# A change to a kernel

A Trainium2 kernel in Tile. Each change is traced through the code before it is run; then its result is given, and at the end why.

## The inputs

From the reference program:

~~~python
D_MODEL = 1024
BATCH = 1
SEQ = 512
DEPTH = 2
DEC_BATCH = 8
DEC_SEQ = 16
PAST_LEN = 256
CHUNK = 64
N_PREV_CHUNKS = 8
WINDOW = N_PREV_CHUNKS * CHUNK
BAND = (N_PREV_CHUNKS + 1) * CHUNK
N_HEADS = 8
HEAD_DIM = 64
ATTN_W = N_HEADS * HEAD_DIM
CONV_W = 512
CONV_K = 3
REL_CLIP = 128
N_REL = 2 * REL_CLIP + 1
D_FF = 2816
EPS = 1e-6
NEG_INF = -1e30
IN_COLS = 3 * CONV_W + 3 * ATTN_W + 2 * D_MODEL
kernel_name = "hybrid_shortconv_chunkband_macaron_step"
_drawn_inputs = setup_inputs
def setup_inputs(seed: int = 0) -> dict:
    key = jax.random.key(seed)
    ks = jax.random.split(key, 24)
    f32 = jnp.float32
    kv_rows = min(WINDOW, PAST_LEN)
    def nrm(k, shape, scale):
        return jax.random.normal(k, shape, f32) * scale
    def gain(k, shape):
        return 1.0 + 0.02 * jax.random.normal(k, shape, f32)
    return {
        "x_prompt": nrm(ks[0], (BATCH, SEQ, D_MODEL), 1.0),
        "x_sample": nrm(ks[1], (DEC_BATCH, DEC_SEQ, D_MODEL), 1.0),
        "cache_k": nrm(ks[2], (DEPTH, DEC_BATCH, kv_rows, N_HEADS, HEAD_DIM), 1.0),
        "cache_v": nrm(ks[3], (DEPTH, DEC_BATCH, kv_rows, N_HEADS, HEAD_DIM), 1.0),
        "state_conv": nrm(ks[4], (DEPTH, DEC_BATCH, CONV_K - 1, CONV_W), 1.0),
        "norm_ffn1": gain(ks[5], (DEPTH, D_MODEL)),
        "w_ffn1_gu": nrm(ks[6], (DEPTH, D_MODEL, 2 * D_FF), D_MODEL ** -0.5),
        "w_ffn1_down": nrm(ks[7], (DEPTH, D_FF, D_MODEL), D_FF ** -0.5),
        "norm_mix": gain(ks[8], (DEPTH, D_MODEL)),
        "w_in": nrm(ks[9], (DEPTH, D_MODEL, IN_COLS), D_MODEL ** -0.5),
        "b_gate": nrm(ks[10], (DEPTH, 2 * D_MODEL), 0.02),
        "w_conv": nrm(ks[11], (DEPTH, CONV_K, CONV_W), CONV_K ** -0.5),
        "rel_bias": nrm(ks[12], (DEPTH, N_HEADS, N_REL), 0.1),
        "w_conv_out": nrm(ks[13], (DEPTH, CONV_W, D_MODEL), CONV_W ** -0.5),
        "w_attn_out": nrm(ks[14], (DEPTH, ATTN_W, D_MODEL), ATTN_W ** -0.5),
        "w_o": nrm(ks[15], (DEPTH, D_MODEL, D_MODEL), D_MODEL ** -0.5),
        "norm_ffn2": gain(ks[16], (DEPTH, D_MODEL)),
        "w_ffn2_gu": nrm(ks[17], (DEPTH, D_MODEL, 2 * D_FF), D_MODEL ** -0.5),
        "w_ffn2_down": nrm(ks[18], (DEPTH, D_FF, D_MODEL), D_FF ** -0.5),
        "norm_final": gain(ks[19], (D_MODEL,)),
    }
def setup_inputs(seed=0):
    import zlib
    import numpy as np
    out = dict(_drawn_inputs(seed))
    spreads = {}
    factors = {'norm_ffn1': 3.304,
     'b_gate': 29.241,
     'rel_bias': 20.466,
     'norm_ffn2': 5.412,
     'norm_final': 8.049}
    for name, (base, spread) in spreads.items():
        noise = np.random.default_rng([zlib.crc32(name.encode()), seed]).standard_normal(out[name].shape)
        drawn = base * np.exp(spread * noise) if base else spread * noise
        out[name] = __import__('jax').numpy.asarray(drawn.astype(out[name].dtype))
    for name, factor in factors.items():
        out[name] = (out[name] * factor).astype(out[name].dtype)
    return out
~~~

## The kernel

This version passes the check below. Parts that the changes do not touch are left out, as marked.

~~~python
from contextlib import ExitStack
import numpy as np
import concourse.bass as bass
import concourse.tile as tile
from concourse import mybir
from concourse._compat import with_exitstack
from concourse.masks import make_identity
F32 = mybir.dt.float32
F32R = mybir.dt.float32r
AF = mybir.ActivationFunctionType
ALU = mybir.AluOpType
PSUM = bass.MemoryType.PSUM
# ... lines 13 to 16 left out
NB = 8
TS = 16
T = SEQ + NB * TS
HT = T // 2
# ... lines 21 to 26 left out
KT = D // P
# ... lines 28 to 54 left out
    at = 0
# ... lines 56 to 60 left out
    at, n = chunk_at(name, j)
    return n == 4 and at >= FFNS[name][1] and at + n < FT
def ffn_order(name):
    chunks, plain = FFNS[name]
    out, held, j0 = [], [], 0
    for n in chunks:
        ms = list(range(KT)) if held else []
        step = max(2, -(-KT // n))
        for j in range(j0, j0 + n):
            out.append(("std" if j < plain else "gu", j))
            if ms and by_seven(name, held[0]):
                while ms and (j - j0 in ROWS or j == j0 + n - 1):
                    out.append(("rows", (ms[:4], held)))
                    ms = ms[4:]
                    if j < j0 + n - 1:
                        break
            elif ms:
                out.append(("down", [(m, held) for m in ms[:step]]))
                ms = ms[step:]
        held = list(range(j0, j0 + n))
# ... lines 81 to 100 left out
        held = 0
# ... lines 102 to 121 left out
        held = 0
# ... lines 123 to 137 left out
def trunk(ctx: ExitStack, tc: tile.TileContext, xin, wst, small, pbias, samplebias, kcache, vcache,
# ... lines 139 to 144 left out
    wp = ctx.enter_context(tc.tile_pool(name="wp", bufs=3))
    tp = ctx.enter_context(tc.tile_pool(name="tp", bufs=4))
# ... lines 147 to 164 left out
        return tp.tile([P, UW], F32, tag="t", name=name)[:, :T]
# ... lines 166 to 176 left out
    assert len(fourth) == wst.shape[0]
    raws, ready = [], []
    sums, pool, spool = {}, [None], [None]
    def load(i):
        while len(raws) <= i:
# ... lines 182 to 185 left out
                raw = wp.tile([P, CH], F32, tag="raw", name=f"raw{n}", bufs=3)
# ... lines 187 to 227 left out
    def prep(i):
        if i < len(ready) or i >= len(slabs):
            return
        assert i == len(ready)
        parts = source(i)
        hi = wp.tile([P, CH], F32R, tag="whi", name=f"whi{i}", bufs=3)
        lo = wp.tile([P, CH], F32R, tag="wlo", name=f"wlo{i}", bufs=3)
# ... lines 235 to 241 left out
    def flush():
        for lo, src, hi in pending:
            DVE.tensor_tensor(out=lo, in0=src, in1=hi.bitcast(F32), op=ALU.subtract)
        pending.clear()
    used = [0]
    def slab(hold=False):
# ... lines 248 to 250 left out
        while len(ready) < min(i + 2, len(slabs)):
# ... lines 252 to 267 left out
    class Tiles:
# ... lines 269 to 271 left out
        def take(self):
            if self.at == self.n:
                self.cur, (kind, _, width) = slab(hold[0])
                assert kind == "plain"
# ... lines 276 to 279 left out
    tiles = Tiles()
# ... lines 281 to 288 left out
    def steps(ps, ops, at=()):
# ... lines 290 to 295 left out
    def product(ps, ops, at=()):
        for _ in steps(ps, ops, at):
            pass
    def block(ps, s, half, ops, ks, start, stop):
        for kp in ks:
# ... lines 301 to 321 left out
            raws.append(wp.tile([P, CH], F32, tag="raw", name="raw0", bufs=3))
# ... lines 323 to 377 left out
    class Expand(Stats):
        def __init__(self, fp, name, goff):
# ... lines 380 to 384 left out
            self.sq = self.rest = None
            self.known = False
        def final(self, m, square=True):
# ... lines 388 to 409 left out
            else:
# ... lines 411 to 418 left out
                def rest():
                    ACT.copy(hi[:, 0:3], O[:, 0:3])
                    self.late.append((lo[:, 0:3], O[:, 0:3], hi[:, 0:3]))
                    if end:
                        self.flush()
                self.rest = rest
                if not end:
                    rest()
# ... lines 427 to 430 left out
        def flush(self):
            for lo, src, hi in self.late:
                DVE.tensor_tensor(out=lo, in0=src, in1=hi.bitcast(F32), op=ALU.subtract)
            self.late.clear()
# ... lines 435 to 467 left out
    def opening(fp, name, goff, n, put, tails):
# ... lines 469 to 471 left out
        whi, wlo = (wp.tile([P, CH], F32R, tag=f"w{t}", name=f"w{t}0", bufs=3) for t in ("hi", "lo"))
# ... lines 473 to 511 left out
        at = {2: {4: begun}, 3: {1: lambda: ex.spread([att(f"nbc{name}_{a}")[:, :HT] for a in range(2)])}}
        for i in range(2 * n):
# ... lines 514 to 537 left out
            if i == max(made):
                ex.rest()
# ... lines 540 to 549 left out
        ex.rest = None
        return ex
    def seven(n, bank, X, c1, u2, c5, first, second, third, last):
        def new(i):
            return bank(f"m{i}{n}")[:, :HT]
        def mul(ps, s, half, x, start):
            for ks in (range(NP // 2), range(NP // 2, NP)):
                block(ps, s, half, x, ks, start, True)
# ... lines 558 to 563 left out
        with soon():
            ACT.copy(c1, pa)
        pb = new("b")
        yield from mul(pb, s, 1, X["21"], True)
        with soon():
            first(pb)
# ... lines 570 to 588 left out
    def gate_up(fp, n, ex, first, tails, put, j, pair, later, at):
        pa, pb, pc = (att(f"p{i}{n}")[:, :HT] for i in "abc")
        def cap(name):
            return fp.tile([P, 2, HT], F32, tag="cap", name=f"{name}{n}", bufs=5)
        def mul(ps, s, half, x, ks, start, stop):
            block(ps, s, half, lambda kp: tuple(z[:, x] for z in ex.ops[kp]), ks, start, stop)
        def spot(name):
            step(later, f"g{at}{name}")
        every, most, end = range(NP), range(NP - 1), range(NP - 1, NP)
        g, u = tmp(f"g{n}"), tmp(f"u{n}")
        t1, t2 = slice(0, HT), slice(HT, T)
        both = cap("c1_")
        c1, u2, c5 = both[:, 0], both[:, 1], cap("c5_")[:, 0]
        rho = ex.rho
        if first:
# ... lines 604 to 606 left out
            ACT.copy(c1, pa)
            if ex.rest:
                ex.rest()
# ... lines 610 to 617 left out
            if new:
                mul(pb, s0, 1, X21, most, True, True)
                mul(pa, s1, 0, XN6, most, False, True)
                mul(pb, s0, 1, X21, end, True, True)
                mul(pa, s1, 0, XN6, end, False, True)
            else:
                mul(pa, s1, 0, XN6, every, False, True)
                mul(pb, s0, 1, X21, every, True, True)
            ACT.copy(u2, pa)
            add(u[:, t1], pb, c1)
# ... lines 628 to 654 left out
        else:
            s0 = quiet()
            mul(pa, s0, 0, X11, every, True, True)
            ACT.copy(c1, pa)
            prep(used[0] + 1)
            spot("e1")
# ... lines 661 to 663 left out
            spot("e2")
            flush()
            mul(pb, s0, 1, X21, every, True, True)
            add(u[:, t1], pb, c1)
# ... lines 668 to 671 left out
            spot("e3")
# ... lines 673 to 675 left out
            spot("e4")
# ... lines 677 to 686 left out
        DVE.tensor_tensor(out=g[:, t1], in0=pa, in1=rho[:, t1], op=ALU.mult)
        ACT.activation(g, g, AF.Silu, scale=-1.0)
        spot("e7")
# ... lines 690 to 706 left out
    class Pair:
# ... lines 708 to 710 left out
        def product(self, n, u, g, hi, lo):
# ... lines 712 to 716 left out
            else:
# ... lines 718 to 721 left out
                self.work = self.rest()
# ... lines 723 to 732 left out
        def rest(self):
            E, O = self.E, self.O
            for o, a, b in ((XN6, E[:, 1], O[:, 4]), (XT4, O[:, XN6], O[:, 3])):
                DVE.scalar_tensor_tensor(out=O[:, o], in0=a, scalar=-1.0, in1=b,
                                         op0=ALU.mult, op1=ALU.subtract)
            DVE.tensor_tensor(out=O[:, XT7], in0=O[:, 4], in1=E[:, 2], op=ALU.subtract)
            yield
            hi, lo = (hp.tile([P, T], F32R, tag=f"h{i}", name=f"t{i}{self.name}") for i in ("hi", "lo"))
            ACT.copy(halves(hi), O[:, 1:3])
            yield
            self.low(halves(lo), halves(hi), O[:, 1:3])
            self.keep((XN6, XT7), hi, lo)
            yield
            hi, lo = (self.fp.tile([P, HT], F32R, tag=f"t4{i}{self.i}", name=f"t4{i}{self.name}", bufs=1)
                      for i in ("hi", "lo"))
            ACT.copy(hi, O[:, 0])
            yield
            self.low(lo, hi, O[:, 0])
            self.keep((XT4,), hi, lo)
            yield
    def step(later, place):
        for p in later:
            while p.done < 5 and p.spots[p.done] == place:
                next(p.work)
                p.done += 1
    def down_rows(fp, n, ms, pairs, tails, later):
        A, B = (acc(f"d{i}{n}") for i in "ab")
        a, b = ([z[:, u, :HT] for u in range(2)] for z in (A, B))
        c = [att(f"dc{n}_{u}")[:, :HT] for u in range(2)]
        t1, t2 = slice(0, HT), slice(HT, T)
        second = ms[0] > 0
# ... lines 764 to 786 left out
        def rows(r, cols):
            return xall[:, ms[r] : ms[r] + 3 : 2, cols]
# ... lines 789 to 796 left out
        c1 = stage("c1_", A)
# ... lines 798 to 804 left out
        take(B, 0, t1)
        send(c1, 0, t1)
# ... lines 807 to 826 left out
        take(A, 1, t1, -0.5)
        flush()
    def ffn(name, fp, ex, goff, after, end=False):
# ... lines 830 to 843 left out
        for what, a in ffn_order(name):
# ... lines 845 to 862 left out
            if what == "rows":
                ms, js = a
                down_rows(fp, f"{name}_{js[0]}_{ms[0]}", ms, [pairs[j] for j in js[::2]], tails, later)
# ... lines 866 to 876 left out
            for m, js in a:
                if js[0] == last and m < 2 and first_two:
                    if m == 0:
                        two_pd = [acc(f"pd{name}_{js[0]}_{i}") for i in range(2)]
                        ws = [[tiles.take() for _ in js] for i in range(2)]
                        for ks in (js[:-1], js[-1:]):
                            for p, w in zip(two_pd, ws):
                                for j in ks:
# ... lines 885 to 894 left out
                if not done:
                    flush()
                if nxt:
                    nxt.final(m)
        hold[0] = False
        if not nxt:
            flush()
        mode.close()
        return nxt
    def mixer(l, after):
        with tc.tile_pool(name=f"yp{l}", bufs=1, reuse_waits="tile") as yp, \
             tc.tile_pool(name=f"op{l}", bufs=1, reuse_waits="tile") as op:
            yas = yp.tile([P, CT, T], F32, name=f"ya{l}")
            h, st, stats = norm(yp, f"m{l}", O_GM + l * KT, yas[:, 0, :])
            rr = st.rr
            yc = yp.tile([P, CT, T], F32, name=f"yc{l}")
            ycp = [yc[:, 2 * i : 2 * i + 2] for i in range(CT // 2)]
            ycs = [yc[:, i] for i in range(CT)]
            spool[0] = op
            ops = Operands(l, op, h, ycs, [yas[:, c, :] for c in range(1, CT)])
            t1, t2 = slice(0, HT), slice(HT, T)
            cs = st.caps[:, t1], st.caps[:, t2], op.tile([P, HT], F32, name=f"c5{l}")
            gates = {}
            def sigmoid(g, m, scale=1.0):
                bg = O_BG + l * 2 * KT + m
                ACT.activation(g, g, AF.Sigmoid, bias=sm[:, bg : bg + 1], scale=scale)
            layout(f"a{l}", 0)
            with tc.tile_pool(name=f"mp{l}", bufs=2, reuse_waits="tile") as mp:
                cn = mp.tile([P, CT, 2 * (1 + NB)], F32, name=f"cn{l}", bufs=1)
                rr2 = mp.tile([P, T], F32, name=f"rr2{l}", bufs=1)
                def pair(n, *given):
                    return seven(f"{l}_{n}", pr, ops.X, *cs, *given)
                def upper(u):
                    return lambda pb: add(u[:, t1], pb, cs[0]), lambda pc: add(u[:, t2], pc, cs[1])
                def lower(g, scale=-1.0):
                    def by(c, src):
                        DVE.scalar_tensor_tensor(out=g[:, c], in0=src, scalar=scale, in1=rr[:, c],
                                                 op0=ALU.mult, op1=ALU.mult)
                    def second(pa):
                        add(g[:, t2], pa, cs[2])
                        by(t2, g[:, t2])
                    return second, lambda pa: by(t1, pa)
                def both(n, u, g, third, last, scale=-1.0):
                    (up1, up2), (lo2, lo1) = upper(u), lower(g, scale)
                    def end1(pc):
                        up2(pc)
                        third()
                    def end2(pa):
                        lo1(pa)
                        last()
                    return pair(n, up1, lo2, end1, end2)
                def gate_pair(m):
                    u, g = gates[m], gates[m + 1] = tmp(f"g{l}_{m}"), tmp(f"g{l}_{m + 1}")
                    def third():
                        DVE.tensor_tensor(out=u, in0=u, in1=rr, op=ALU.mult)
                        sigmoid(u, m)
                    return both(f"g{m}", u, g, third, lambda: sigmoid(g, m + 1))
                def others():
                    DVE.tensor_tensor(out=rr2, in0=rr, in1=rr, op=ALU.mult)
                    for c in range(0, CT, 2):
                        for i in range(c, c + 2):
                            yield from conv(l, i, pair, upper, cs[2], rr2, cn, ycs[i])
                        u, g = tmp(f"b{l}_{c}"), tmp(f"b{l}_{c + 1}")
                        def third():
                            DVE.tensor_tensor(out=u, in0=u, in1=rr, op=ALU.mult)
                            DVE.tensor_tensor(out=ycs[c], in0=ycs[c], in1=u, op=ALU.mult)
                        def last():
                            DVE.tensor_tensor(out=ycs[c + 1], in0=ycs[c + 1], in1=g, op=ALU.mult)
                        yield from both(f"b{c}", u, g, third, last)
                    POOL.dma_start(co[l], cn)
                    yield from gate_pair(0)
                with tc.manual_schedule(engines={mybir.EngineType.PE}):
                    attention(l, h, st, stats, ops, mp, yas, ycp, both, others())
            layout(f"g{l}", 1)
            with tc.tile_pool(name=f"gp{l}", bufs=1, reuse_waits="tile") as gp, \
                 tc.manual_schedule(engines=ORDERED):
                hold[0] = True
                mo = outputs(l, gp, ops.X, st, cs, yc, yas, sigmoid, gates)
        ex = after()
        with tc.manual_schedule(engines=ORDERED):
# ... lines 975 to 984 stand in the diff
                else:
                    po = acc(f"po{l}_{m}")
                    product(po, mo)
                ex.weights(m)
                DVE.tensor_tensor(out=halves(x[m]), in0=two(po), in1=halves(x[m]), op=ALU.add)
                if m < KT - 1:
                    flush()
                ex.final(m)
        return ex
    class Operands:
        def __init__(self, l, pool, h, first, second):
            self.l, self.h = l, h
            self.ts = [tuple(pool.tile([P, 3, HT], F32R, name=f"t{i}{l}_{kp}") for i in ("hi", "lo"))
                       for kp in range(NP)]
            self.a = [halves(z) for z in first]
            self.b = [halves(second[kp % len(second)]) for kp in range(NP)]
            t1, t2 = slice(0, HT), slice(HT, T)
            of_h = lambda odd, c: lambda kp: tuple(z[:, c] for z in h[2 * kp + odd])
            made = lambda i: lambda kp: tuple(z[:, i] for z in self.ts[kp])
            self.X = {"11": of_h(0, t1), "T5": of_h(0, t2), "21": of_h(1, t1), "22": of_h(1, t2),
                      "N6": made(0), "T7": made(1), "T4": made(2)}
        def gains(self, kp):
            e, o = (O_GM + self.l * KT + k for k in (2 * kp, 2 * kp + 1))
            return sm[:, e : e + 1], sm[:, o : o + 1], less[:, o - O_GM : o - O_GM + 1]
        def minus(self, out, a, s, b):
            DVE.scalar_tensor_tensor(out=out, in0=a, scalar=s, in1=b, op0=ALU.mult, op1=ALU.subtract)
        def parts(self, hi, lo, z):
            ACT.copy(hi, z)
            DVE.tensor_tensor(out=lo, in0=z, in1=hi.bitcast(F32), op=ALU.subtract)
        def early(self, kp):
            a, b = self.a[kp], self.b[kp]
            ge, _, no = self.gains(kp)
            ACT.activation(b[:, 1], x[2 * kp][:, HT:], AF.Copy, scale=ge)
            self.minus(a[:, 1], x[2 * kp][:, :HT], ge, b[:, 1])
            self.minus(a[:, 0], x[2 * kp + 1][:, HT:], no, a[:, 1])
            self.parts(*(z[:, 0] for z in self.ts[kp]), a[:, 0])
        def late(self, kp):
            a, b = self.a[kp], self.b[kp]
            _, go, no = self.gains(kp)
            self.minus(b[:, 0], x[2 * kp + 1][:, HT:], go, b[:, 1])
            self.minus(b[:, 1], x[2 * kp + 1][:, :HT], no, a[:, 0])
            self.parts(*(z[:, 1:3] for z in self.ts[kp]), b)
        def t5(self, kp):
            self.parts(*(z[:, HT:] for z in self.h[2 * kp]), self.a[kp][:, 1])
    def outputs(l, gp, X, st, cs, yc, yas, sigmoid, gates):
        rr, t1, t2 = st.rr, slice(0, HT), slice(HT, T)
        spare = gp.tile([P, CT, T], F32, name=f"mm{l}")
        mm = [z[:, i] for z in (yc, spare) for i in range(CT)]
        x11, x21, x22, xN6, xT5, xT7, xT4 = (X[i] for i in ("11", "21", "22", "N6", "T5", "T7", "T4"))
        c1, u2, c5 = cs
# ... lines 1035 to 1047 stand in the diff
            DVE.tensor_tensor(out=out, in0=out, in1=g, op=ALU.mult)
        def gate_pair(m):
            n = f"{l}_{m}"
            pa, pb, pc = (att(f"q{i}{n}")[:, :HT] for i in "abc")
            if m % 6 == 4:
                u, g = (gp.tile([P, T], F32, tag="g", name=f"g{n}{i}", bufs=2) for i in "ab")
            else:
                u, g = tmp(f"g{n}"), tmp(f"g{n}_1")
            gates[m], gates[m + 1] = u, g
            s0 = quiet()
            block(pa, s0, 0, x11, every, True, True)
            ACT.copy(c1, pa)
            prep(used[0] + 1)
# ... lines 1061 to 1068 stand in the diff
            ACT.copy(u2, pa)
            spot()
            block(pc, s1, 1, xT5, every, True, True)
# ... lines 1072 to 1077 stand in the diff
            flush()
            ahead()
            block(pc, s2, 1, x22, every, False, True)
            ACT.copy(u[:, t2], pc)
            accumulate(u[:, t2], u2)
            s3 = slab(True)[0]
            block(pa, s3, 0, xT4, every, False, True)
            DVE.tensor_tensor(out=g[:, t1], in0=pa, in1=rr[:, t1], op=ALU.mult)
            flush()
            spot()
            def finish():
                times(u, rr)
# ... lines 1090 to 1096 stand in the diff
            pairs = [{k: (hi[:, i, c], lo[:, i, c]) for c, k in enumerate((XT5, XT7, XT4, XN6, X11, X21, X22))}
                     for i in range(2)]
            def low(i, c, z):
                DVE.tensor_tensor(out=lo[:, i, c], in0=z, in1=hi[:, i, c].bitcast(F32), op=ALU.subtract)
            def blocks():
                ACT.copy(hi[:, :, 4], v[:, :, 0, 0])
                for i in range(2):
                    ACT.copy(hi[:, i, 5:7], v[:, i, 1])
                low(slice(0, 2), 4, v[:, :, 0, 0])
                DVE.tensor_tensor(out=v[:, :, 0, 0], in0=v[:, :, 0, 0], in1=v[:, :, 0, 1], op=ALU.subtract)
            def sums():
                for i in range(2):
                    low(i, slice(5, 7), v[:, i, 1])
                DVE.tensor_tensor(out=v[:, :, 0, 1], in0=v[:, :, 1, 1], in1=v[:, :, 0, 1], op=ALU.subtract)
                for a, b in ((v[:, :, 0, 0], v[:, :, 1, 1]), (v[:, :, 1, 1], v[:, :, 1, 0])):
                    DVE.scalar_tensor_tensor(out=b, in0=a, scalar=-1.0, in1=b, op0=ALU.mult, op1=ALU.subtract)
            def parts():
                for i in range(2):
                    ACT.copy(hi[:, i, :4], v[:, i].rearrange("p o t c -> p (o t) c"))
            def lows():
                for i in range(2):
                    low(i, slice(0, 4), v[:, i].rearrange("p o t c -> p (o t) c"))
            jobs.extend([blocks, sums, parts, lows])
            return pairs
        def unit(name, m0, pairs, to, direct):
            n = f"{name}{l}_{m0}"
            A, B = (acc(f"{i}{n}") for i in "ab")
            C = [att(f"c{i}{n}")[:, :HT] for i in range(2)]
            a, b = ([z[:, i, :HT] for i in range(2)] for z in (A, B))
            def mul(ps, s, half, kind, start):
                for i in range(2):
                    for k, pair in enumerate(pairs):
                        kp = half * NP + 2 * i + k
                        wh, wl = (z[:, kp * P : (kp + 1) * P] for z in s)
                        xh, xl = pair[kind]
                        for j, (w, y) in enumerate(((wh, xh), (wh, xl), (wl, xh))):
                            PE.matmul(ps[i], w, y, start=start and k == 0 and j == 0,
                                      stop=k == 1 and j == 2, skip_group_check=True)
            def copy(out, ps, scale=1.0):
                for d, z in ((out, two(A if ps is a else B)),) if ps is not C else zip((out[:, 0], out[:, 1]), C):
                    ACT.activation(d, z, AF.Copy, scale=scale)
            def put(r, c, ps, z, scale=1.0):
                out = to[:, r::2, c]
                if direct:
                    for d, s, e in (((out, two(A if ps is a else B), z),) if ps is not C
                                    else [(out[:, i], C[i], z[:, i]) for i in range(2)]):
                        DVE.scalar_tensor_tensor(out=d, in0=s, scalar=scale, in1=e, op0=ALU.mult, op1=ALU.add)
                else:
                    copy(out, ps, scale)
                    accumulate(out, z)
            s0 = quiet()
            mul(a, s0, 0, X11, True)
            copy(z0[:, :, t1], a)
            prep(used[0] + 1)
            begin()
            flush()
            spot()
            mul(b, s0, 1, X21, True)
            put(0, t1, b, z0[:, :, t1])
            s1 = slab(True)[0]
            flush()
            mul(a, s1, 0, XN6, False)
            copy(z0[:, :, t2], a)
            spot()
            mul(C, s1, 1, XT5, True)
            copy(z1, C, -1.0)
            s2 = slab(True)[0]
            spot()
            mul(a, s2, 0, XT7, False)
            put(1, t2, a, z1, -1.0)
            flush()
            ahead()
            mul(C, s2, 1, X22, False)
            put(0, t2, C, z0[:, :, t2])
            s3 = slab(True)[0]
            ahead()
            mul(a, s3, 0, XT4, False)
            copy(to[:, 1::2, t1], a, -1.0)
            flush()
            spot()
        def weigh(name, m0, to, ms):
            for m in ms:
                i = m - m0
                times(to[:, i], gates[m + (KT if name == "ao" else 0)])
        def give(ms):
# ... lines 1182 to 1190 stand in the diff
                        then(ms)
                jobs.append(job)
# ... lines 1193 to 1199 stand in the diff
        unit("co", 4, xs, spare, False)
        later("co", 4, spare)
# ... lines 1202 to 1220 stand in the diff
        nt = T // P
        NQ = SEQ // P
        KS = PAST + TS
        bd = mp.tile([P, NB, npair, 2 * TS], F32, name=f"bd{l}", bufs=1)
        POOL.memset(bd, 0.0)
        ks = mp.tile([P, npair, NB * TS], F32, name=f"ks{l}", bufs=1)
        qa, ka = {}, {}
        def qk(p):
            q = qa[p] = mp.tile([P, T], F32, name=f"q{l}_{p}", tag="q")
            k = ka[p] = mp.tile([P, T], F32, name=f"k{l}_{p}", tag="k")
            def queries():
                DVE.scalar_tensor_tensor(out=q, in0=q, scalar=HD ** -0.5, in1=rr, op0=ALU.mult, op1=ALU.mult)
                for e in range(2):
                    r = slice(e * HD, (e + 1) * HD)
                    POOL.tensor_copy(bd[r, :, p, e * TS : (e + 1) * TS],
                                     q[r, SEQ:].rearrange("p (b t) -> p b t", b=NB))
            def keys():
                POOL.dma_start(ko[l, :, p, :], k)
                POOL.tensor_copy(ks[:, p, :], k[:, SEQ:])
            return both(f"qk{p}", q, k, queries, keys)
        def work():
            for p in range(1, npair):
                yield from qk(p)
            yield from others
        def fill(n):
            for _ in range(n):
                next(stream, None)
        rc = norms.r
        norms.bank = pr(f"nps{l}")
        pv = [att(f"pv{l}_{i}") for i in range(nt - 1)] + [pr(f"pv{l}_{nt - 1}")]
        for c in range(KT // 2):
            wh, wl = chunk()
            for kk in range(2):
                if (c, kk) in ((2, 0), (3, 1)):
                    stats[c - 2]()
                xh, xl = h[2 * c + kk]
                for t in range(nt):
                    for j, (w, xx) in enumerate(((wh, xh), (wh, xl), (wl, xh))):
                        PE.matmul(pv[t], xx[:, t * P : (t + 1) * P],
                                  w[:, kk * AW : (kk + 1) * AW],
                                  start=c == 0 and kk == 0 and j == 0,
                                  stop=c == KT // 2 - 1 and kk == 1 and j == 2)
        vs = [mp.tile([P, AW], F32, name=f"v{l}_{t}", bufs=1) for t in range(nt)]
        for t in (nt - 1, *range(nt - 1)):
            ACT.activation(vs[t], pv[t], AF.Copy, scale=rc[:, t : t + 1])
            POOL.dma_start(vo[l, t], vs[t])
        vnew = vs[NQ]
        for make, kp in ((ops.early, 0), (ops.early, 1), (ops.early, 2), (ops.late, 0), (ops.early, 3),
                         (ops.late, 1), (ops.late, 2), (ops.late, 3)):
            make(kp)
        for i, _ in enumerate(qk(0)):
            if i == 3:
                for kp in range(NP):
                    ops.t5(kp)
        stream = work()
        offs = [sum(P * (i + 1) for i in range(n)) for n in range(NQ)]
        weights = {}
        def scores(p):
            heads = [2 * p + e for e in range(2)]
            bias, ss, st = [], [], []
            for hh in heads:
                n = f"{l}_{hh}"
                bias.append(mp.tile([P, SEQ], F32, name=f"bias{n}", tag="bias"))
                POOL.dma_start(bias[-1], pbias[l, hh])
                POOL.memset(bias[-1][0:CHUNK, SEQ - CHUNK :], NEG)
                ss.append(mp.tile([P, offs[-1] + SEQ], F32, name=f"s{n}", tag="s") if p % 2
                          else ycp[hh % 2].rearrange("p a t -> p (a t)"))
                st.append(mp.tile([P, 4, NQ], F32, name=f"st{n}", tag="st", bufs=4))
            for rows in ((0, 2), (3,), (1,)):
                pss = [(pr if rows == (1,) else att)(f"pss{l}_{hh}_{rows[0]}") for hh in heads]
                spans, o = [], 0
                for i in rows:
                    spans.append((i, slice(o, o + (i + 1) * P)))
                    o = spans[-1][1].stop
                for i, c in spans:
                    for e in range(2):
                        r = slice(e * HD, (e + 1) * HD)
                        PE.matmul(pss[e][:, c], qa[p][r, i * P : (i + 1) * P], ka[p][r, : (i + 1) * P],
                                  start=True, stop=True)
                for i, c in spans:
# ... lines 1301 to 1357 left out
        held, ptx = {}, [None]
        def sscores(b):
# ... lines 1360 to 1371 left out
            for e, kc in enumerate(kcs):
                POOL.tensor_copy(kc[:, :, PAST:], ks[:, e * npair // 2 : (e + 1) * npair // 2, rows])
# ... lines 1374 to 1440 left out
    def conv(l, c, pair, upper, c5, rr2, cn, y):
        n = f"{l}_{c}"
        t1, t2 = slice(0, HT), slice(HT, T)
# ... lines 1444 to 1458 left out
        yield from pair(f"cv{c}", first, lambda pa: add(y[:, t2], pa, c5), third,
                        lambda pa: minus(u[:, 2 : 2 + HT], pa, ct[:, t1]))
# ... lines 1461 to 1470 left out
    class Final:
# ... lines 1472 to 1475 left out
        def all(self, ops):
# ... lines 1477 to 1479 left out
            A, B = PARTS
# ... lines 1481 to 1573 left out
def _stream(i):
# ... lines 1575 to 1581 left out
    for l in range(L):
        def ffn(name, gu, down):
# ... lines 1584 to 1586 left out
            for what, a in ffn_order(name):
# ... lines 1588 to 1597 left out
                elif what == "rows":
                    parts.append(chunks(held))
                    held = []
                    ms, js = a
                    parts.append(chunks([d[m][js[0] + o : js[-1] + 1 : 2] for r in range(2)
                                         for o in range(2) for m in ms[r::2]]))
# ... lines 1604 to 1612 left out
        held = []
# ... lines 1614 to 1685 left out
~~~

## The check

Each version is built for the chip and then run in the instruction-level simulator with its race detector on. The run must end, and the outputs must be finite and agree with the reference within bounds. A version can fail by a data race, a semaphore race, a deadlock, NaN or inf, wrong values, a read of memory that it has not written, or a refusal by the build. The simulator fills memory that was never written with NaN and refuses most reads of bytes that still belong to an earlier tile. Tile gives a tile its slot at its first write; tiles of one tag take their slots in the order in which the code first writes them, while other ready work may be reordered; a deadlock over slots is found when the kernel is built.

## Change 1, to the kernel above

~~~diff
--- before.py
+++ after.py
@@ -975,10 +975,11 @@
             hold[0] = True
             pos = [acc(f"po{l}_{m}") for m in range(2)]
             ws = [[tiles.take() for _ in mo] for _ in pos]
-            for ks in (range(KT // 2), range(KT // 2, KT)):
+            for ks in (range(KT // 2), (4, 6, 5, 7)):
                 for po, w in zip(pos, ws):
                     for k in ks:
                         multiply(po, w[k], mo[k], k == 0, k == KT - 1)
+            flush()
             for m in range(KT):
                 if m < 2:
                     po = pos[m]
@@ -1035,13 +1036,12 @@
         z0 = gp.tile([P, 2, T], F32, name=f"z0{l}")
         z1 = halves(st.caps)
         every = range(NP)
-        jobs, mo = [], []
+        jobs, mo = [], {}
         def spot():
             if jobs:
                 jobs.pop(0)()
-        def drain():
-            while jobs:
-                spot()
+        def rest():
+            pass
         def accumulate(out, z):
             POOL.dma_start(out, z, accum_op=ALU.add)
         def times(out, g, scale=1.0):
@@ -1061,8 +1061,6 @@
             flush()
             spot()
             block(pb, s0, 1, x21, every, True, True)
-            ACT.copy(u[:, t1], pb)
-            accumulate(u[:, t1], c1)
             s1 = slab(True)[0]
             flush()
             block(pa, s1, 0, xN6, every, False, True)
@@ -1072,6 +1070,8 @@
             ACT.copy(c5, pc)
             s2 = slab(True)[0]
             spot()
+            ACT.copy(u[:, t1], pb)
+            accumulate(u[:, t1], c1)
             block(pa, s2, 0, xT7, every, False, True)
             ACT.copy(g[:, t2], pa)
             accumulate(g[:, t2], c5)
@@ -1090,7 +1090,7 @@
                 sigmoid(u, m)
                 times(g[:, t2], rr[:, t2])
                 sigmoid(g, m + 1, -1.0)
-            jobs.append(finish)
+            jobs.extend([rest, finish])
         def operands(src, name):
             v = src.rearrange("p (i o) (t c) -> p i o t c", o=2, t=2)
             hi, lo = (gp.tile([P, 2, 7, HT], F32R, tag=f"x{i}", name=f"{name}{i}{l}") for i in ("hi", "lo"))
@@ -1182,9 +1182,10 @@
             for m in ms:
                 hi, lo = (hp.tile([P, T], F32R, tag=f"h{i}", name=f"m{l}_{m}{i}") for i in ("hi", "lo"))
                 split(hi, lo, mm[m])
-                mo.append((hi, lo))
+                mo[m] = hi, lo
         def later(name, m0, to, then=None):
-            for ms in ((m0, m0 + 2), (m0 + 1, m0 + 3)):
+            jobs.append(rest)
+            for ms in ((m0 + 1, m0 + 3), (m0, m0 + 2)):
                 def job(ms=ms):
                     weigh(name, m0, to, ms)
                     if then:
@@ -1193,7 +1194,6 @@
         xs = operands(yc, "yc")
         gate_pair(2)
         gate_pair(4)
-        drain()
         unit("co", 0, xs, yc, False)
         later("co", 0, yc)
         gate_pair(6)
@@ -1202,19 +1202,18 @@
         xs = operands(yas, "ya")
         gate_pair(8)
         gate_pair(10)
-        drain()
         unit("ao", 0, xs, yas, False)
         later("ao", 0, yas, lambda ms: [accumulate(mm[m], yas[:, m]) for m in ms])
         gate_pair(12)
         gate_pair(14)
         jobs.extend([lambda: give((0, 1)), lambda: give((2, 3))])
         unit("ao", 4, xs, yas, True)
-        drain()
+        assert not jobs
         for m in (4, 6, 5, 7):
             times(yas[:, m - 4], gates[KT + m])
             add(mm[m], mm[m], yas[:, m - 4])
-        give(range(4, KT))
-        return mo
+            give((m,))
+        return [mo[m] for m in range(KT)]
     def attention(l, h, norms, stats, ops, mp, yas, ycp, both, others):
         rr = norms.rr
         npair = H // 2
~~~

### Trace

**Step 1. The diff, hunk by hunk.**
- Mixer: the second half of the k order becomes `(4, 6, 5, 7)` over two PSUM tiles `pos`. One `flush()` is added before the output loop.
- `outputs` head: `mo` becomes a dict, `drain` goes, and an empty `rest` appears.
- `gate_pair`: `ACT.copy(u[:, t1], pb)` and `accumulate(u[:, t1], c1)` move from just after the x21 block to after the third `spot()`. This touches PSUM `pb`, `u` (tag "t", bufs=4, or tag "g", bufs=2) and `c1` in `st.caps`.
- The end of the pair queues `[rest, finish]`.
- `give` stores by key. `later` queues `rest` first, then the odd rows, then the even rows.
- Three `drain()` calls go, an `assert not jobs` comes, and the last gives go one at a time in the order 4, 6, 5, 7. A list is returned.

**Step 2. The job queue by hand.** Does every job still run, and before its consumer? `gate_pair` calls `spot()` four times: after the x11 block, after the u2 copy, after taking s2, and at the end. `unit` also calls it four times.
- `operands(yc)` queues blocks, sums, parts, lows. Pair 2 runs all four, then queues rest, finish2.
- Pair 4: rest, finish2, two empty spots. Queue: rest, finish4.
- Unit co 0: rest, finish4. Its `later` queues rest, j(1,3), j(0,2).
- Pair 6: rest, j(1,3), j(0,2). Queue: rest, finish6.
- Unit co 4: rest, finish6. Queue: rest, j(5,7), j(4,6), and then the four `ya` jobs, seven in all.
- Pair 8: rest, j(5,7), j(4,6), blocks. Queue: sums, parts, lows, rest, finish8.
- Pair 10: sums, parts, lows, rest. Queue: finish8, rest, finish10.
- Unit ao 0: finish8, rest, finish10, one empty spot. `later` queues rest, j(1,3), j(0,2).
- Pair 12: all three. Queue: rest, finish12.
- Pair 14: rest, finish12. Queue: rest, finish14, then give(0,1) and give(2,3).
- Unit ao 4: rest, finish14, give(0,1), give(2,3). The queue is empty.

So `assert not jobs` holds, with no spot to spare in the last unit.

**Step 3. Operands before units.** Could a unit read `hi`/`lo` that no job has written? Unit co 0 follows pair 2, which ran `lows`. Unit ao 0 first reads X11 before its own first spot, so `blocks` must precede it; all four `ya` jobs had run by then, `lows` at pair 10's third spot. The `xhi`/`xlo` tiles have one slot each (pool `bufs=1`). The `ya` tiles are first written by `blocks`, at pair 8's fourth spot, after unit co 4's last matmul on the `yc` tiles. No read is early and no slot is claimed before its release.

**Step 4. Gates before weighing.** Is each `gates[i]` finished when `weigh` reads it?
- co 0 reads 0 to 3 in pair 6. finish2 ran in pair 4, and pair 0 comes from `others` through `both`, whose end calls apply the sigmoid.
- co 4 reads 4 to 7 in pair 8. finish4 ran in unit co 0 and finish6 in unit co 4.
- ao 0 reads 8 to 11 in pair 12. finish8 and finish10 ran in unit ao 0.
- The closing loop reads 12 to 15. finish12 ran in pair 14 and finish14 at unit ao 4's second spot.

Each finish precedes its use. `u` and `g` are bound per call, so a deferred `finish` works on its own pair.

**Step 5. Slots of the gate tiles.** Does a tile's first write wait on a reader that stands later in an ordered stream? That would be a deadlock if it closed a cycle.
- Tag "t" has four slots. Gates 0 to 3 fill them. Pair 6's `u` is now first written after its third spot, which has just run j(0,2); j(1,3) ran one spot before. All four slots are free by then, and `g` comes after `u`.
- Pair 8 takes the two remaining slots, and gates 6 and 7 were read by its third spot.
- Pair 12 needs the slots of 6 and 7, read in pair 8. Pair 14 needs those of 8 and 9, read by j(1,3) and j(0,2) in pair 12.
- Tag "g" has two slots: gates 4, 5 and then 10, 11. Gates 4 and 5 were last read in pair 8, and pair 10 writes after that.

Every release stands earlier in the code than the claim. The move of the `u` write makes this easier, since the job reordering put even rows second.

**Step 6. The moved copy.** Can `pb` or `c1` be overwritten before it is used? Between the x21 block and the new place the code writes `pa`, `u2`, `pc` and `c5`, and none of these is `pb` or `c1`. The intervening spots run jobs on `yc`, `spare`, `xhi`/`xlo` or older gates. `c1` is next written by the next pair's `ACT.copy(c1, pa)` or by a unit's `z1` copy, later in the code, so the builder's dependency tracking holds that write until the accumulate has read it. ACT reads PSUM and writes SBUF, which is legal. The Trainium skill's DMA page warns that an accumulating DMA needs earlier accesses of the same bytes waited for; copy, accumulate and `times(u, rr)` touch the same tile in that code order and Tile issues those waits. The copy of `u[:, t2]` covers other columns.

**Step 7. Rows and accumulates.** With odd rows weighed first, is `to` complete? All of a unit's puts precede its `later`, so both orders see full rows. For ao 0, `accumulate(mm[m], yas[:, m])` follows `times` on that row. Unit ao 4 overwrites `yas` later, and that write-after-read is on a tracked tile. give(0,1) and give(2,3) read `mm` after these accumulates.

**Step 8. `mo` and the product order.** Keys 0 to 3 come from the two jobs, and 4, 6, 5, 7 from the loop, so `[mo[m] for m in range(KT)]` finds all eight. The chain runs 0, 1, 2, 3, 4, 6, 5, 7, with start at 0 and stop at `k == 7`, still last. `w[k]` pairs with `mo[k]`, so the sum is the same up to rounding. The Trainium skill's PSUM page wants the first matmul to clear the bits: each `po` begins at k=0, so it does.

**Step 9. Where `lo` of `mo` is written.** `split` is left out, and it may defer its subtract to `flush()`. give(2,3) now follows unit ao 4's last printed flush. The old code's give of 4 to 7 also came after that flush, and the `tiles.take()` calls for the two `pos` tiles stand before any multiply, so rows 2 and 3 join rows 4 to 7 under the same treatment. The bodies of `slab` and `split` are unseen; nothing printed separates the two groups.

**Step 10. The added `flush()`.** It puts pending DVE subtractions ahead of the first `x[0]` add. A `wlo` slot (bufs=3) is released by matmuls already issued, the two `pos` chains or earlier. Nothing there needs the add, so no cycle forms. The flushes in the output loop for m = 0 and m = 1 find a cleared list.

**Step 11. Weighing.** No fault is found on the printed lines. The riskiest new access is pair 6's delayed first write of `u` into a "t" slot with the reordered weighing; the third `spot()` directly above `ACT.copy(u[:, t1], pb)` closes it. The remaining doubt is in the unseen `split`, `slab` and `hp` depth. The forecast is a pass.

Verdict before the run: it passes the check (chance of passing: 88 in 100).

### Result

The version passed the check. It also gave the right result on a Trainium2 chip.

## Why change 1 passed

A near version deadlocked:

~~~text
DeadlockException: Deadlock detected!
Tile g0_6_7536 (needed by I-7567, InstTensorCopy from kernel.py::1064) is waiting for a slot of tag 't' of pool 'tp' (bufs=4); all of that tag's slots are held by g0_0_6947, g0_1_6948, g0_2_1_7135, g0_2_7134.
Tile raw102_7733 (needed by I-7734, InstDMACopy from kernel.py::188) is waiting for a slot of tag 'raw' of pool 'wp' (bufs=3); all of that tag's slots are held by raw100_7601, raw101_7623, raw99_7492.
If the tiles on a line above must be live at the same time, raise bufs= for their tag or give some of them another tag.
  line 1666, in kernel: with tile.TileContext(nc) as tc:
~~~

From that version to this one:

~~~diff
--- before.py
+++ after.py
@@ -1062,6 +1062,4 @@
             spot()
             block(pb, s0, 1, x21, every, True, True)
-            ACT.copy(u[:, t1], pb)
-            accumulate(u[:, t1], c1)
             s1 = slab(True)[0]
             flush()
@@ -1073,4 +1071,6 @@
             s2 = slab(True)[0]
             spot()
+            ACT.copy(u[:, t1], pb)
+            accumulate(u[:, t1], c1)
             block(pa, s2, 0, xT7, every, False, True)
             ACT.copy(g[:, t2], pa)
~~~

The place most easily broken is the slot that pair 6's `u` takes in tag 't' (bufs=4). When pair 6 starts, gates 0 to 3 hold all four slots, and the jobs queued by `later("co", 0, yc)` free them. The new `jobs.append(rest)` makes the first `spot()` of pair 6 run `rest`. The weighing of rows 1 and 3 therefore runs at the second spot, and that of rows 0 and 2 at the third. In this version `ACT.copy(u[:, t1], pb)`, the first write of `u`, stands after the third spot, so every reader that releases those slots is earlier in the code.

The near version had the copy right after `block(pb, s0, 1, x21, every, True, True)`, between the first and second spots, ahead of both weighings. Its message shows `g0_6_7536`, needed by an InstTensorCopy, waiting for a slot while `g0_0_6947`, `g0_1_6948`, `g0_2_7134` and `g0_2_1_7135` hold the slots. These are gates 0 to 3.

The rule, that a tile takes its slot at its first write, comes from the check's text; the message shows the consequence. The wait of `raw102_7733` is likely a follow-on. The exact engine path closing the cycle is likely an in-order queue stuck behind the copy, and it stays an inference, because parts of `slab` and `prep` and the setting of `ORDERED` are not printed.

The trace in hindsight. The forecast was right. Step 5 decided it, by placing pair 6's `u` after the spots running j(1,3) and j(0,2). One clause there is false: the move "makes this easier, since the job reordering put even rows second". The move is needed with this queue, as the near run deadlocked without it, and the reason is the `rest` placed ahead of both weighings; in either row order both came after the old write.

The recounted job queue of step 2, the last unit's four jobs on four spots included, holds. The result settles step 11's doubt about unseen `split`, `slab` and `hp` for this run. Step 9 rested on left-out `split` and `slab`, and step 10 on left-out `slab`. Step 6's list of what the intervening spots touch is incomplete: in pair 12 they run j(1,3) and j(0,2) on `yas`, and pair 10's `parts` and `lows` read `yas`; its conclusion stands, since none of these jobs writes `pb` or `c1`.

To carry over. When a change delays queued jobs by one `spot()`, as the added `rest` does here, recount which spot runs the last readers of each full tag, and check that the next tile of that tag is first written after enough of them to free its slot.
